# A change to a kernel

A Trainium2 kernel in raw Bass. Each change is traced through the code before it is run; then its result is given, and at the end why.

## The inputs

From the reference program:

~~~python
D_MODEL = 1024
BATCH = 1
SEQ = 1024
DEPTH = 1
DEC_BATCH = 8
DEC_SEQ = 4
PAST_LEN = 4096
PAGE_SIZE = 128
N_META = 16
MIX_WIDTH = D_MODEL
GLA_HEADS = 4
GLA_DV = MIX_WIDTH // 2 // GLA_HEADS
GLA_DK = GLA_DV // 2
GLA_GATE_RANK = 16
GLA_TAU = 16.0
GLA_CHUNK = 64
MLA_HEADS = 8
MLA_DV = MIX_WIDTH // 2 // MLA_HEADS
MLA_NOPE = 64
MLA_ROPE = 32
MLA_Q_LORA = 384
MLA_KV_LORA = 256
MLA_SCALE = (MLA_NOPE + MLA_ROPE) ** -0.5
ROPE_BASE = 10000.0
Q_BLOCK = 128
D_FF = 2816
CONV_W = 3
DN_ALPHA = (2.0 * DEPTH) ** 0.25
DN_BETA = (8.0 * DEPTH) ** -0.25
NORM_EPS = 1e-5
NEG_INF = -1e30
IN_SIZES = (GLA_HEADS * GLA_DK, GLA_HEADS * GLA_DK, GLA_HEADS * GLA_DV, GLA_HEADS * GLA_DV,
            GLA_GATE_RANK, MLA_Q_LORA, MLA_KV_LORA, MLA_ROPE)
IN_OFFSETS = tuple(int(o) for o in np.cumsum(IN_SIZES)[:-1])
IN_COLS = int(sum(IN_SIZES))
V_START = 2 * GLA_HEADS * GLA_DK
V_END = V_START + GLA_HEADS * GLA_DV
kernel_name = 'hymba_gla_mla_deepnorm_step'
~~~

The reference program's inputs, by name, type and shape:

~~~text
x_prompt: float32 [1, 1024, 1024]
x_sample: float32 [8, 4, 1024]
cache_ckv: float32 [320, 128, 256]
cache_krope: float32 [320, 128, 32]
page_table: int32 [8, 32]
state_gla: float32 [8, 4, 64, 128]
state_conv: float32 [8, 2, 2816]
meta_tokens: float32 [16, 1024]
ln_emb_g: float32 [1024]
ln_emb_b: float32 [1024]
w_in: float32 [1024, 2224]
w_gate_up: float32 [16, 256]
b_gate: float32 [256]
gla_norm_g: float32 [128]
mla_q_norm_g: float32 [384]
mla_kv_norm_g: float32 [256]
w_uq: float32 [384, 768]
w_uk: float32 [256, 512]
w_uv: float32 [256, 512]
w_o: float32 [1024, 1024]
ln1_g: float32 [1024]
ln1_b: float32 [1024]
w_ffn_in: float32 [1024, 5632]
conv_w: float32 [3, 2816]
conv_b: float32 [2816]
w_down: float32 [2816, 1024]
ln2_g: float32 [1024]
ln2_b: float32 [1024]
~~~

## The kernel

This version passes the check below. Parts that the changes do not touch are left out, as marked.

~~~python
from contextlib import ExitStack
import numpy as np
import concourse.bass as bass
from concourse import mybir
ALU = mybir.AluOpType
ACT = mybir.ActivationFunctionType
AX = mybir.AxisListType
F32 = mybir.dt.float32
F32R = mybir.dt.float32r
I32 = mybir.dt.int32
P = 128
D = 1024
KC = D // P
SEQ = 1024
N_META = 16
DEC_B, DEC_T = 8, 4
NS = DEC_B * DEC_T
T = NS + N_META + SEQ
ROWS0 = NS + N_META
NT = 1 + SEQ // P
# ... lines 21 to 23 left out
GH, GK, GV, RANK = 4, 64, 128, 16
TAU = 16.0
CH = 64
MH, NOPE, ROPE, VD = 8, 64, 32, 64
QD = NOPE + ROPE
QL, KVL = 384, 256
MLA_SCALE = QD ** -0.5
DFF = 2816
FC = DFF // P
ALPHA = 2.0 ** 0.25
EPS = 1e-5
NEG = -1e30
# ... lines 36 to 43 left out
C_ID, C_COS, C_SIN, C_CM, C_SN, C_SEG = 0, 128, 272, 416, 544, 608
C_N = 624
V_ROWS = {"q_norm": 0, "b_gate": 3, "gla_norm": 5, "conv_w": 6, "conv_b": 72}
V_N = 94
def shape_constants():
# ... lines 49 to 72 left out
    g[:, P:] = (q // CH == k // CH) & (q <= k)
    s = np.ones((P, T), np.float32)
    s[:, list(range(0, NS, DEC_T)) + [NS] + list(range(ROWS0, T, CH))] = 0.0
# ... lines 76 to 80 left out
def build(nc, ins, outs):
    with ExitStack() as ctx:
        base = 16512
        limit = 229344 - base
        def at(name, shape, off, dt=F32):
            n = int(np.prod(shape[1:])) * 4
            assert off + n <= limit, (name, off, n, limit)
            return nc.alloc_sbuf_tensor_at(name, list(shape), dt, offset=base + off)
        def sem(name):
            return ctx.enter_context(nc.semaphore(name))
        ps = ctx.enter_context(nc.psum_tensor("ps", [P, 8, 512], F32))
        consts = at("consts", [P, C_N], 0)
# ... lines 93 to 101 left out
        E0 = 14688
        ident = consts[:, C_ID:C_ID + P]
        O_RING, O_DECAY, O_QG = E0 + 68608, E0 + 101376, E0 + 118528
        O_V, O_GATE, O_ZT = E0 + 135680, E0 + 154112, E0 + 172544
# ... lines 106 to 108 left out
        w_raw = [at(f"w_raw{i}", [P, KC, 256], o) for i, o in enumerate(W_AT)]
        w_lo = [at(f"w_lo{i}", [P, KC, 256], o, F32R) for i, o in enumerate(W_AT)]
        w_hi = [at(f"w_hi{i}", [P, KC, 256], o + 8192, F32R) for i, o in enumerate(W_AT)]
        qg = at("qg", [P, 2, T], O_QG)
        kg = at("kg", [P, 2, T], O_QG + 8576)
        v_t = at("v_t", [P, NT, 512], O_V)
        gate_t = at("gate_t", [P, NT, 512], O_GATE)
        zt = at("zt", [P, NT, ZT], O_ZT)
        qlat = at("qlat", [P, 2, DEC_B, MH, DEC_T], 5440)
        qrs = at("qrs", [QD, DEC_B, MH, DEC_T], 7488)
        krs = at("krs", [QD, NS], 8512)
        mrow = at("mrow", [P, NT, 4], 8640)
        rsum = at("rsum", [P, 4, 2], 8800)
# ... lines 122 to 151 left out
        group_done = sem("group_done")
# ... lines 153 to 155 left out
        def dve_settle(ins):
            steps["dve"] += 1
            ins.then_inc(dve_step, 1)
            nc.vector.wait_ge(dve_step, steps["dve"])
# ... lines 160 to 169 left out
            nc.tensor.matmul(out, ah, bh, start=start, stop=False)
            nc.tensor.matmul(out, ah, bl, start=False, stop=False)
            return nc.tensor.matmul(out, al, bh, start=False, stop=stop)
# ... lines 173 to 179 stand in the diff
        groups = [(s, i) for i in TILES for s in (0, 1)]
        for s in range(2, len(SLABS)):
            if SLABS[s][0] in "qk":
                groups += [(s, (m, n)) for m in range(2) for n in range(3)]
            else:
                groups += [(s, i) for i in TILES]
        last_group = {s: max(n for n, (t, _) in enumerate(groups) if t == s) for s in range(len(SLABS))}
        MMB = 6
        def load_x(sp, i):
# ... lines 189 to 191 left out
            if i == 0:
                sp.dma_start(xs[0][0:NS, :], ins["x_sample"].rearrange("b t d -> (b t) d")).then_inc(x_loaded[0], 16)
                sp.dma_start(xs[0][NS:ROWS0, :], ins["meta_tokens"]).then_inc(x_loaded[0], 16)
# ... lines 195 to 198 left out
        def load_w(sp, s):
            if s > S_TAIL:
                sp.wait_ge(group_done, last_group[W_SLOT.index(W_SLOT[s]) if W_TURN[s] == 1 else s - 2] + 1)
            _, c, n = SLABS[s]
            sp.dma_start(w_raw[W_SLOT[s]][:, :, 0:n],
                         ins["w_in"][:, c:c + n].rearrange("(k p) n -> p k n", p=P)).then_inc(w_loaded[W_SLOT[s]], 16)
        def w_hi_act(act, s):
            n, slot = SLABS[s][2], W_SLOT[s]
            act.wait_ge(w_loaded[slot], 16 * (W_TURN[s] + 1))
            nc.scalar.activation(w_hi[slot][:, :, 0:n], w_raw[slot][:, :, 0:n], ACT.Copy).then_inc(w_hi_done, 1)
        def w_lo_dve(dve, s):
            n, slot = SLABS[s][2], W_SLOT[s]
            dve.wait_ge(w_hi_done, s + 1)
            nc.vector.tensor_tensor(w_lo[slot][:, :, 0:n], w_raw[slot][:, :, 0:n],
                                    w_hi[slot][:, :, 0:n].bitcast(F32), ALU.subtract).then_inc(w_split, 1)
        def sp_ab(sp):
# ... lines 215 to 221 left out
            sp.dma_start(kvg[:, :], ins["mla_kv_norm_g"].rearrange("(a d) -> a d", a=1).broadcast_to((P, KVL))).then_inc(const_loaded, 16)
# ... lines 223 to 241 left out
        def norm_stats(j, n, x):
            st = stat[0:n, 16 * j:16 * j + 12].rearrange("p (a s) -> p a s", a=2)
            nc.vector.bn_stats(st[:, 0, :], x[:, 0:512])
            dve_settle(nc.vector.bn_stats(st[:, 1, :], x[:, 512:1024]))
            return nc.vector.bn_aggr(stat[0:n, 16 * j + 12:16 * j + 14], stat[0:n, 16 * j:16 * j + 12])
        def norm_rstd(j, n):
            r = stat[0:n, 16 * j + 14:16 * j + 15]
            pool_settle(nc.gpsimd.tensor_scalar(r, stat[0:n, 16 * j + 13:16 * j + 14], EPS, None, ALU.add))
            return nc.gpsimd.tensor_tensor(r, r, mhalf[0:n, 0:1], ALU.pow)
        def norm_apply(j, n, x):
            dve_settle(nc.vector.scalar_tensor_tensor(out=x, in0=x, scalar=stat[0:n, 16 * j + 12:16 * j + 13],
                                                      in1=lng[0:n, :], op0=ALU.subtract, op1=ALU.mult))
            return nc.vector.scalar_tensor_tensor(out=x, in0=x, scalar=stat[0:n, 16 * j + 14:16 * j + 15],
                                                  in1=lnb[0:n, :], op0=ALU.mult, op1=ALU.add)
        def dve_ab(dve):
# ... lines 257 to 278 left out
            nc.vector.tensor_scalar(pagef[:, :, :], ptab[:, :].unsqueeze(2).broadcast_to((DEC_B * N_PAGES // 4, 4, 32)), 32.0, None,
                                    mult).then_inc(pages_ready, 1)
            low_half(NT - 1)
            dve.wait_ge(turned, 2 * NT + 1)
            nc.vector.tensor_scalar(row_at[:, :], ps[:, 1, P:P + DEC_B * N_PAGES // 4], lane[:, 0:1], None, add).then_inc(pages_ready, 1)
# ... lines 284 to 286 left out
            dve.wait_ge(group_out, last_group[S_TAIL] + 1)
# ... lines 288 to 297 left out
            for i in range(NT):
# ... lines 299 to 301 left out
                nc.vector.scalar_tensor_tensor(out=x, in0=x, scalar=mrow[:, i, 3:4], in1=kvg[:, :],
                                               op0=ALU.mult, op1=ALU.mult).then_inc(rms_done, 1)
# ... lines 304 to 332 left out
        def products(dve):
            dve.wait_ge(group_out, last_group[S_K] + 1)
# ... lines 335 to 341 left out
            nc.vector.scalar_tensor_tensor(out=qg[:, :, :], in0=qg[:, :, :], scalar=GK ** -0.5, in1=t_e[:, :, :],
                                           op0=ALU.mult, op1=ALU.mult).then_inc(decayed, 1)
# ... lines 344 to 346 left out
        def pool_ab(pool):
            pool_settle(nc.gpsimd.memset(mhalf[:, :], -0.5))
            nc.gpsimd.memset(v_t[:, 0, :], 0.0).then_inc(v_zeroed, 1)
# ... lines 350 to 366 left out
            for c, n, kind in ((Z_C, KVL, "ckv"), (Z_R, ROPE, "krope")):
                pool.dma_start(outs[kind + "_sample"].rearrange("b t c -> (b t) c"), zt[0:NS, 0, c:c + n]).then_inc(latent_stored, 16)
                pool.dma_start(outs[kind + "_prompt"][0, 0:N_META, :], zt[NS:ROWS0, 0, c:c + n]).then_inc(latent_stored, 16)
                pool.dma_start(outs[kind + "_prompt"][0, N_META:, :].rearrange("(i p) c -> p i c", p=P),
                               zt[:, 1:, c:c + n]).then_inc(latent_stored, 16)
        def mm_group(pe, g):
# ... lines 373 to 390 left out
            last.then_inc(group_done, 1)
# ... lines 392 to 424 left out
        def turn_rank(pe, b):
            if b == 0:
                pe.wait_ge(group_out, last_group[0] + 1)
# ... lines 428 to 443 left out
        def act_ab(act):
            for t, name in ((lng, "ln_emb_g"), (lnb, "ln_emb_b")):
                act.dma_start(t[:, :], ins[name].rearrange("(a d) -> a d", a=1).broadcast_to((P, D))).then_inc(gain_loaded, 16)
            act.dma_start(consts[:, :], ins["c_f32"]).then_inc(table_c_loaded, 16)
            def out_group(g):
                s, what = groups[g]
                kind, cw, n = SLABS[s]
                act.wait_ge(group_done, g + 1)
# ... lines 452 to 461 left out
                else:
                    r = rows(what)
                    src = ps[0:r, bank, 0:n]
                    dst, c = {"v": (v_t, cw - W_V), "g": (gate_t, cw - W_G), "t": (zt, cw - W_TAIL)}[kind]
# ... lines 466 to 482 left out
            while g < len(groups):
# ... lines 484 to 489 left out
                elif g == last_group[S_TAIL]:
                    act.wait_ge(group_out, g + 1)
                    act.wait_ge(h_ready, NT)
                    for i in range(NT):
                        for j, (c, n) in enumerate(((Z_Q, QL), (Z_C, KVL))):
# ... lines 495 to 508 left out
        def rank_out(act, b):
            act.wait_ge(a_turned, b + 1)
            if b == 0:
                for i in range(XS):
                    act.wait_ge(h_stored[i], 16 * (3 if i == 0 else 2))
                nc.scalar.activation(aT[:, 0:ROWS0], ps[0:RANK, 0, 0:ROWS0], ACT.Copy)
                nc.scalar.activation(aT[:, ROWS0:432], ps[0:RANK, 0, P:512], ACT.Copy).then_inc(a_out, 1)
# ... lines 516 to 518 left out
        def logit_out(act, j):
# ... lines 520 to 524 left out
            nc.scalar.activation(t_x[:, m, c:c + n], ps[:, j % 2, 0:n], ACT.Identity,
                                 bias=vcol[:, V_ROWS["b_gate"] + m:V_ROWS["b_gate"] + m + 1]).then_inc(gate_out, 1)
        def log_gate(act, m):
            act.wait_ge(gate_out, 3 * m + 3)
            act_settle(nc.scalar.activation(t_a[:, m, :], t_x[:, m, :], ACT.Abs))
            act_settle(nc.scalar.activation(t_a[:, m, :], t_a[:, m, :], ACT.Exp, scale=-1.0))
            nc.scalar.activation(t_a[:, m, :], t_a[:, m, :], ACT.Ln, bias=1.0).then_inc(log_done, 1)
        def decays(act):
            act.wait_ge(offset_done, 1)
            nc.scalar.activation(t_b[:, :, :], t_b[:, :, :], ACT.Exp, scale=1 / TAU).then_inc(exp_done, 1)
            act.wait_ge(offset_done, 2)
            nc.scalar.activation(t_e[:, :, :], t_a[:, :, :], ACT.Exp, scale=1 / TAU).then_inc(exp_done, 1)
            act.wait_ge(exp_done, 2)
            nc.scalar.activation(t_a[:, :, :], t_a[:, :, :], ACT.Exp, scale=-1 / TAU).then_inc(exp_done, 1)
            for s0, run in zip((0, 8, 9), RUNS):
                n = (run[1] - run[0]) // run[2]
                for m in range(2):
                    last = nc.scalar.activation(ebl[:, m, s0:s0 + n], by_run(t_x, m, run)[:, :, run[2] - 1], ACT.Exp,
                                                scale=1 / TAU)
            act_settle(last)
            nc.scalar.activation(t_x[:, :, :], t_x[:, :, :], ACT.Exp, scale=1 / TAU).then_inc(exp_done, 1)
# ... lines 546 to 550 left out
        ptab = at("ptab", [DEC_B * N_PAGES // 4, 4], O_DECAY + 64, I32)
        pagef = at("pagef", [DEC_B * N_PAGES // 4, 4, 32], O_DECAY + 128)
        row_at = at("row_at", [P, DEC_B * N_PAGES // 4], 3520, I32)
        scanm = at("scanm", [P, T], O_GATE + 8576)
# ... lines 555 to 561 stand in the diff
        osb = [at(f"osb{i}", [P, 2, 2, GV], E0 + 8384 + 2048 * i) for i in range(2)]
        kdt = [at(f"kdt{i}", [P, 2, P], E0 + 12864 + 1024 * i) for i in range(2)]
        qbz = at("qbz", [P, 2, DEC_B, ROWS0], E0 + 14912)
        sq = at("sq", [P, GH, GV], E0 + 17984)
        orow = at("orow", [P, 2, 8], E0 + 20032)
        sst = [at(f"sst{i}", [P, 2, GV], E0 + 21440 + 1024 * i) for i in range(4)]
# ... lines 568 to 578 left out
        gla_zeroed = sem("gla_zeroed")
        att_done = sem("att_done")
        att_masked = sem("att_masked")
# ... lines 582 to 587 stand in the diff
        osb_ready = sem("osb_ready")
        osum_ready = sem("osum_ready")
        orstd_ready = sem("orstd_ready")
        og_ready = sem("og_ready")
        og_turned = sem("og_turned")
# ... lines 593 to 604 stand in the diff
        def pe_c(pe):
            pe.wait_ge(group_out, len(groups))
            pe.wait_ge(decayed, 1)
            def scores(i):
                r, c = rows(i), col0(i)
                if i >= 1:
                    pe.wait_ge(att_masked, 2 * i)
                for h in range(GH):
                    p = GK * (h % 2)
                    last = nc.tensor.matmul(ps[0:r, h % 2, P * (h // 2):P * (h // 2) + r],
                                            kg[p:p + GK, h // 2, c:c + r], qg[p:p + GK, h // 2, c:c + r],
                                            start=True, stop=True)
                last.then_inc(att_done, 1)
                if i >= 1:
                    pe.wait_ge(kdt_out, i)
                for m in range(2):
                    last = nc.tensor.transpose(ps[0:r, 6, P * m:P * m + P], kd[:, m, c:c + r], ident)
                last.then_inc(kd_turned, 1)
            def updates(i):
                pe.wait_ge(kdt_out, i + 1)
                for c in range(2):
                    if i >= 2:
                        pe.wait_ge(state_ready, 3 + 2 * (i - 2) + c)
                    for h in range(GH):
                        p = GK * (h % 2)
                        last = nc.tensor.matmul(ps[p:p + GK, 2 + c, P * (h // 2):P * (h // 2) + P],
                                                kdt[i % 2][CH * c:CH * c + CH, h // 2, p:p + GK],
                                                v_t[CH * c:CH * c + CH, i, P * h:P * h + P], start=True, stop=True)
                    last.then_inc(u_done, 1)
            def outputs(i):
                r, c0 = rows(i), col0(i)
                pe.wait_ge(att_masked, 2 * (i + 1))
# ... lines 637 to 657 stand in the diff
                pe.wait_ge(og_ready, i + 1)
                if i >= 1:
                    pe.wait_ge(og_out, i)
                for h in range(GH):
                    last = nc.tensor.transpose(ps[:, 7, P * h:P * h + r], osb[i % 2][0:r, h // 2, h % 2, :],
                                               ident[0:r, 0:r])
                last.then_inc(og_turned, 1)
            scores(0)
# ... lines 666 to 692 stand in the diff
                    turn(i - 2)
        def act_c(act):
            act.wait_ge(group_done, len(groups))
            def kdt_copy(i):
                r = rows(i)
                act.wait_ge(kd_turned, i + 1)
                if i == 0:
                    act.wait_ge(gla_zeroed, 1)
                if i >= 2:
                    act.wait_ge(u_done, 2 + 2 * (i - 2) if i > 2 else 2)
                nc.scalar.activation(kdt[i % 2][0:r, :, :], ps[0:r, 6, 0:256].rearrange("p (m k) -> p m k", m=2),
                                     ACT.Copy).then_inc(kdt_out, 1)
# ... lines 705 to 713 left out
            def og_copy(i):
                r, c = rows(i), col0(i)
                act.wait_ge(og_turned, i + 1)
                nc.scalar.activation(catT[:, 0:GH, c:c + r],
# ... lines 718 to 726 stand in the diff
                if 0 <= i - 2 < NT:
                    og_copy(i - 2)
        def dve_c(dve):
            dve.wait_ge(group_done, len(groups))
            dve_settle(nc.vector.memset(orow[:, :, :], 0.0))
            nc.vector.memset(att[0][:, :, :, :], 0.0).then_inc(gla_zeroed, 1)
            nc.vector.memset(att[1][:, :, :, :], 0.0).then_inc(gla_zeroed, 1)
            nc.vector.memset(qbz[:, :, :, :], 0.0).then_inc(gla_zeroed, 1)
            dve.wait_ge(gla_zeroed, 3)
            for m in range(2):
                for b in range(DEC_B):
                    last = nc.vector.tensor_copy(qbz[:, m, b, DEC_T * b:DEC_T * (b + 1)],
                                                 qb[:, m, DEC_T * b:DEC_T * (b + 1)])
            last.then_inc(gla_zeroed, 1)
            def mask(i):
                r = rows(i)
                dve.wait_ge(att_done, i + 1)
                if i >= 2:
                    dve.wait_ge(o_done, i - 1)
                g = gmask[0:r, (0 if i == 0 else P):(0 if i == 0 else P) + r]
                for h in range(2):
                    for m in range(2):
                        last = nc.vector.copy_predicated(att[i % 2][0:r, h, m, 0:r], g,
                                                         ps[0:r, h, P * m:P * m + r])
                    last.then_inc(att_masked, 1)
            def states(i):
                for c in range(2):
                    dve.wait_ge(u_done, 2 + 2 * (i - 1) + c + 1)
                    n = 2 * (i - 1) + c
                    if n >= 3:
                        dve.wait_ge(o_done, 1 + (n - 3) // 2 + 1)
                    for m in range(2):
                        last = nc.vector.scalar_tensor_tensor(
                            out=sst[(n + 1) % 4][:, m, :], in0=sst[n % 4][:, m, :], scalar=ebl[:, m, 9 + n:10 + n],
                            in1=ps[:, 2 + c, P * m:P * m + P], op0=mult, op1=add)
                    last.then_inc(state_ready, 1)
                    dve.wait_ge(state_ready, 2 + n + 1)
            def squares(i):
                r = rows(i)
                dve.wait_ge(osb_ready, 2 * (i + 1))
                x = osb[i % 2][0:r, :, :, :].rearrange("p m h e -> p (m h) e")
                if i >= 1:
                    dve.wait_ge(osum_ready, i)
                dve_settle(nc.vector.tensor_tensor(sq[0:r, :, :], x, x, mult))
                if i >= 2:
                    dve.wait_ge(og_ready, i - 1)
                nc.vector.tensor_reduce(orow[0:r, i % 2, 0:4], sq[0:r, :, :], AX.X, add).then_inc(osum_ready, 1)
                dve_settle(nc.vector.tensor_tensor(x, x, gate_t[0:r, i, :].rearrange("p (h e) -> p h e", h=GH), mult))
            def scale(i):
                r = rows(i)
                x = osb[i % 2][0:r, :, :, :].rearrange("p m h e -> p (m h) e")
                dve.wait_ge(orstd_ready, i + 1)
# ... lines 779 to 790 stand in the diff
                dve.wait_ge(u_done, m + 1)
# ... lines 792 to 808 stand in the diff
                pool.wait_ge(osum_ready, i + 1)
                pool_settle(nc.gpsimd.tensor_scalar(orow[0:r, i % 2, 4:8], orow[0:r, i % 2, 0:4], 1.0 / GV, EPS, mult, add))
                nc.gpsimd.tensor_tensor(orow[0:r, i % 2, 4:8], orow[0:r, i % 2, 4:8],
                                        mhalf[0:r, 0:4], ALU.pow).then_inc(orstd_ready, 1)
                if i == 0:
                    pool.wait_ge(state_ready, 2)
                    for m in range(2):
                        pool.dma_start(outs["gla_sample"][:, 2 * m:2 * m + 2, :, :].rearrange("b h d e -> (h d) b e"),
                                       s_in[:, m, :, :]).then_inc(state_stored, 16)
            pool.wait_ge(state_ready, 2 + 16)
            pool.dma_start(outs["gla_prompt"][0].rearrange("(m h) d e -> (h d) m e", m=2),
                           sst[16 % 4][:, :, :]).then_inc(state_stored, 16)
        qT = at("qT", [P, MH, T], E0)
        kT = at("kT", [P, MH, T], E0 + 34304)
        w_uq = at("w_uq_sb", [P, 3, MH, QD], E0 + 68608 + 17152)
        w_uqn = at("w_uqn", [P, 3, MH, NOPE], E0 + 102912)
        w_uqr = at("w_uqr", [P, 3, MH, ROPE], E0 + 102912 + 6144)
# ... lines 826 to 831 left out
        w_ukT = at("w_ukT", [NOPE, MH, 2, P], E0 + 161728)
        probs = [at(f"probs{i}", [P, N_META + SEQ], E0 + 117760 + 4160 * i) for i in range(2)]
# ... lines 834 to 839 stand in the diff
        prep_done = sem("prep_done")
        prep_act = sem("prep_act")
# ... lines 842 to 854 left out
        for g, key in enumerate(prep):
# ... lines 856 to 858 left out
        def out_of_psum(eng, key):
            eng.wait_ge(prep_act, act_at[index[key] + 1])
# ... lines 861 to 868 stand in the diff
            sp.dma_start(w_uv[:, :, :], ins["w_uv"].rearrange("(k p) n -> p k n", p=P)).then_inc(mla_loaded, 16)
            sp.dma_start(w_uk[:, :, :], ins["w_uk"].rearrange("(k p) n -> p k n", p=P)).then_inc(mla_loaded, 16)
        def pe_prep(pe):
            pe.wait_ge(og_out, NT)
            pe.wait_ge(mla_loaded, 48)
            for g, key in enumerate(prep):
# ... lines 875 to 885 left out
                elif kind in ("cq", "ckv"):
                    r = rows(i)
                    pe.wait_ge(rms_done, i + 1)
                    for j, (c, n) in enumerate([(Z_Q + P * k, P) for k in range(3)] if kind == "cq" else
# ... lines 890 to 927 left out
                                                    qT[0:NOPE, h, 0:NS], start=True, stop=True)
                last.then_inc(prep_done, 1)
        def act_prep(act):
            act.wait_ge(og_ready, NT)
            act.wait_ge(o_done, NT)
            act.wait_ge(state_stored, 48)
            for g, key in enumerate(prep):
                kind, i = key[0], key[1]
                if not ACT_N[kind]:
                    continue
                act.wait_ge(prep_done, g + 1)
# ... lines 939 to 959 left out
                else:
                    for c in range(2):
                        last = nc.scalar.activation(qlat[:, c, :, :, :].rearrange("p b h t -> p h b t"),
                                                    ps[:, bank, 256 * c:256 * c + 256]
                                                    .rearrange("p (h b t) -> p h b t", h=MH, b=DEC_B), ACT.Copy)
                last.then_inc(prep_act, 1)
        def dve_prep(dve):
            dve.wait_ge(og_out, NT)
            dve.wait_ge(state_stored, 48)
            dve.wait_ge(mla_loaded, 48)
            for k in range(3):
                for w, a, b in ((w_uqn, 0, NOPE), (w_uqr, NOPE, QD)):
                    last = nc.vector.tensor_scalar(w[:, k, :, :], w_uq[:, k, :, a:b],
                                                   vcol[:, V_ROWS["q_norm"] + k:V_ROWS["q_norm"] + k + 1], None, mult)
            last.then_inc(uq_scaled, 1)
            for g, key in enumerate(prep):
# ... lines 976 to 980 left out
                if kind == "ckv":
# ... lines 982 to 984 left out
                    last = nc.vector.tensor_copy(kT[NOPE:QD, :, c:c + r],
                                                 ps[0:ROPE, bank, 256:256 + r].unsqueeze(1).broadcast_to((ROPE, MH, r)))
# ... lines 987 to 996 left out
                elif kind == "qr":
# ... lines 998 to 1003 left out
                    cos = consts[0:r, C_COS + 16 * i:C_COS + 16 * i + 16].unsqueeze(1).broadcast_to((r, MH, 16))
                    sin = consts[0:r, C_SIN + 16 * i:C_SIN + 16 * i + 16].unsqueeze(1).broadcast_to((r, MH, 16))
                    for j, (a, b) in enumerate(((x1, cos), (x2, sin), (x2, cos), (x1, sin))):
                        last = nc.vector.tensor_tensor(rtmp[0:r, j, :, :], a, b, mult)
                    dve_settle(last)
                    nc.vector.tensor_tensor(qrot[i % 2][0:r, :, 0:16], rtmp[0:r, 0, :, :], rtmp[0:r, 1, :, :], sub)
                    last = nc.vector.tensor_tensor(qrot[i % 2][0:r, :, 16:32], rtmp[0:r, 2, :, :], rtmp[0:r, 3, :, :], add)
                last.then_inc(prep_dve, 1)
            out_of_psum(dve, prep[-1])
            nc.vector.tensor_copy(qrs[NOPE:QD, :, :, :].rearrange("p b h t -> p h b t"),
                                  qT[NOPE:QD, :, 0:NS].rearrange("p h (b t) -> p h b t", b=DEC_B))
# ... lines 1015 to 1028 left out
        att_jobs += [(t, p, 2 + 2 * (8 * p + n) + 1) for p in range(MH // 2) for n, t in enumerate(TILE_ORDER)]
        job_of_last = {k: j for j, (_, _, k) in enumerate(att_jobs)}
# ... lines 1031 to 1054 left out
        def pe_d(pe):
# ... lines 1056 to 1058 left out
            def scores(k):
                what, h = att_steps[k]
                if k >= 2:
                    pe.wait_ge(probs_done, k - 1)
                bank = 2 * (k % 2)
                if what == "tail":
                    for b in range(3):
                        w = 512 if b < 2 else N_META
                        for e in range(4):
                            o = ps[32 * e:32 * e + 32, bank + b, 0:w] if b < 2 else ps[32 * e:32 * e + 32, 6 + k, X_TAIL:X_TAIL + w]
                            hh = 4 * h + e
                            last = nc.tensor.matmul(o, qT[0:QD, hh, NS + POS_T:NS + POS_T + 32],
                                                    kT[0:QD, hh, NS + 512 * b:NS + 512 * b + w], start=True, stop=True)
                else:
                    c, n = NS + P * what, n_keys(k)
                    for b in range((n + 511) // 512):
                        w = min(512, n - 512 * b)
                        last = nc.tensor.matmul(ps[:, bank + b, 0:w], qT[0:QD, h, c:c + P],
                                                kT[0:QD, h, NS + 512 * b:NS + 512 * b + w], start=True, stop=True)
                last.then_inc(score_done, 1)
# ... lines 1079 to 1090 left out
            def values(j):
# ... lines 1092 to 1098 left out
                if what == "tail":
                    for e2, b in [(e2, b) for e2 in range(2) for b in range(SEQ // P + 1)]:
                        for e in (2 * e2, 2 * e2 + 1):
                            h = 4 * p + e
                            o = ps[VD * (e % 2):VD * (e % 2) + VD, bank, 32 * (e // 2):32 * (e // 2) + 32]
                            w, x = (v_h[:, b, VD * h:VD * h + VD], ptb[k % 3][:, b, 32 * e:32 * e + 32]) if b < SEQ // P else \
                                (v_tail[:, VD * h:VD * h + VD], pt_tail[k][:, 32 * e:32 * e + 32])
                            last = nc.tensor.matmul(o, w, x, start=b == 0, stop=b == SEQ // P)
                else:
                    for b in range(what + 1):
                        for e in range(2):
                            h = 2 * p + e
                            last = nc.tensor.matmul(ps[VD * e:VD * e + VD, bank, 0:P], v_h[:, b, VD * h:VD * h + VD],
                                                    ptb[(k - 1 + e) % 3][:, b, :], start=b == 0, stop=b == what)
                last.then_inc(pv_done, 1)
            scores(0)
            scores(1)
            for k in range(N_ATT + 1):
                if k + 2 < N_ATT:
                    scores(k + 2)
# ... lines 1119 to 1122 left out
        def act_d(act):
            act_prep(act)
            def exps(k):
# ... lines 1126 to 1131 left out
                last = nc.scalar.activation(probs[k % 2][:, 0:n], s[:, 0:n], ACT.Exp, bias=mx[:, k % 2, 2:3], scale=-1.0,
                                            accum_out=rsum[:, k % 4, 0:1])
                if what == "tail":
                    last = nc.scalar.activation(probs[k % 2][:, SEQ:SEQ + N_META], ps[:, 6 + k, X_TAIL:X_TAIL + N_META],
                                                ACT.Exp, bias=mx[:, k % 2, 2:3], scale=-1.0, accum_out=rsum[:, k % 4, 1:2])
                last.then_inc(probs_done, 1)
            def pt_out(k):
                for j, blocks in enumerate(pt_groups(k)):
# ... lines 1140 to 1164 left out
        def dve_d(dve):
            dve_prep(dve)
            def maxes(k):
# ... lines 1168 to 1174 left out
                if what == "tail":
                    x, t = s[:, POS_T:SEQ], ps[:, 6 + k, X_TAIL:X_TAIL + N_META]
                    c = wide[:, SEQ:SEQ + 32]
                    last = dve_settle(nc.vector.tensor_tensor(x, x, c[:, 0:SEQ - POS_T], add))
                    nc.vector.tensor_tensor_reduce(out=s[:, 0:n], in0=s[:, 0:n], in1=wide[:, 0:1].broadcast_to((P, n)),
                                                   scale=-MLA_SCALE, scalar=-NEG, op0=add, op1=ALU.min, accum_out=m[:, 0:1])
                    dve_settle(nc.vector.tensor_tensor_reduce(out=t, in0=t, in1=c[:, SEQ - POS_T:32], scale=-MLA_SCALE, scalar=-NEG,
                                                              op0=add, op1=ALU.min, accum_out=m[:, 1:2]))
                    last = nc.vector.tensor_tensor(m[:, 2:3], m[:, 0:1], m[:, 1:2], ALU.min)
                else:
                    last = nc.vector.tensor_tensor_reduce(out=s[:, 0:n], in0=s[:, 0:n], in1=wide[:, SEQ - n:SEQ], scale=-MLA_SCALE,
                                                          scalar=-NEG, op0=add, op1=ALU.min, accum_out=m[:, 2:3])
                last.then_inc(max_done, 1)
            def pt_out(k):
                for j, blocks in enumerate(pt_groups(k)):
# ... lines 1190 to 1198 left out
            def row_sums(j):
                what, p, k = att_jobs[j]
                dve.wait_ge(probs_done, k + 1)
                if j >= 2:
# ... lines 1203 to 1213 stand in the diff
                dve.wait_ge(pv_done, j + 1)
                dve.wait_ge(r_out, j + 1)
                bank = 6 + j % 2
                if what == "tail":
                    for e in range(2):
                        a = slice(VD * e, VD * e + VD)
                        last = nc.vector.tensor_tensor(
                            catT[a, GH + 2 * p:GH + 2 * p + 2, NS + SEQ:T],
                            ps[a, bank, 0:64].rearrange("p (a q) -> p a q", a=2)[:, :, 16:32],
                            rb[j % 2][a, :].rearrange("p (a b q) -> p a b q", a=2, b=2)[:, :, e, 16:32], mult)
                else:
                    c = NS + P * what
                    last = nc.vector.tensor_tensor(catT[:, GH + p, c:c + P], ps[:, bank, 0:P], rb[j % 2][:, :], mult)
# ... lines 1227 to 1239 left out
        SLOTS = 3
        SETS = DEC_B // 4 * N_PAGES // 4
# ... lines 1242 to 1244 left out
        ring_r = [at(f"ring_r{i}", [P, 4, P], E0 + o)
                  for i, o in enumerate((126080, 128128, 130752, 132800, 135104, 137152, 169920, 191680, 193728))]
        pastT = [at(f"pastT{i}", [P, 4, 2, 512], o) for i, o in enumerate((E0 + 32768, E0 + 139200))]
        pastr = [at(f"pastr{i}", [QD, 4, 512], o) for i, o in enumerate((E0 + 117760, E0 + 155584))]
# ... lines 1249 to 1251 left out
        olT = at("olT", [P, 2, DEC_B, MH, DEC_T], E0 + 109056)
        sst_m = at("sst_m", [P, 18, 5], E0 + 111104)
        M_MAX, M_NEG, M_ALPHA, M_SUM, M_L = range(5)
# ... lines 1255 to 1329 left out
        def pe_e(pe):
            wait_group_out(pe, pt_base[-1] - 1)
            pe.wait_ge(o_out, N_JOBS)
            def turn_set(z):
                slot = z % SLOTS
                pe.wait_ge(set_loaded[slot], 64 * (z // SLOTS + 1))
# ... lines 1336 to 1344 left out
            def scores(k):
                g, s, z = s_steps[k]
                if k >= 2:
                    pe.wait_ge(sprob_done, k - 1)
                bank = 4 + k % 2
                n = NS if s is None else 512
                if s is not None:
                    wait_turn_out(pe, N_TURN * z + 8)
                    wait_turn_out(pe, N_TURN * z + 7)
                for c in range(3):
                    for b in range(4):
                        bb = 4 * g + b
                        q = (qlat[:, c, bb, :, :] if c < 2 else qrs[NOPE:QD, bb, :, :]).rearrange("p h t -> p (h t)")
                        if s is None:
                            x = ckvT[:, c, 0:NS] if c < 2 else krs[NOPE:QD, :]
                        else:
                            x = pastT[z % 2][:, b, c, :] if c < 2 else pastr[z % 2][NOPE:QD, b, :]
                        last = nc.tensor.matmul(ps[32 * b:32 * b + 32, bank, 0:n], q, x, start=c == 0, stop=c == 2)
                last.then_inc(ss_done, 1)
# ... lines 1364 to 1425 left out
        def act_e(act):
# ... lines 1427 to 1430 left out
            def exps(k):
# ... lines 1432 to 1439 left out
                nc.scalar.activation(sprob[k % 2][:, 0:n], ps[:, 4 + k % 2, 0:n], ACT.Exp, bias=sst_m[:, k, M_NEG:M_NEG + 1],
                                     scale=MLA_SCALE, accum_out=sst_m[:, k, M_SUM:M_SUM + 1]).then_inc(sprob_done, 1)
# ... lines 1442 to 1473 left out
        def dve_e(dve):
            dve.wait_ge(o_out, N_JOBS)
            dve.wait_ge(latent_stored, 96)
            def maxes(k):
# ... lines 1478 to 1487 left out
                nc.vector.tensor_scalar(sst_m[:, k, M_NEG:M_NEG + 1], m, -MLA_SCALE, None, mult).then_inc(smax_done, 1)
            def accumulate(k):
# ... lines 1490 to 1507 left out
                if s == 7:
                    dve_settle(nc.vector.reciprocal(sst_m[:, k, M_SUM:M_SUM + 1], l))
                    nc.vector.tensor_scalar(o, o, sst_m[:, k, M_SUM:M_SUM + 1], None, mult).then_inc(so_scaled, 1)
# ... lines 1511 to 1542 left out
        def sp_f(sp):
# ... lines 1544 to 1546 left out
            for t, name in ((lng, "ln1_g"), (lnb, "ln1_b")):
                sp.dma_start(t[:, :], ins[name].rearrange("(a d) -> a d", a=1).broadcast_to((P, D))).then_inc(gain_loaded, 16)
# ... lines 1549 to 1723 left out
        def act_g(act):
# ... lines 1725 to 1733 left out
            def body(c, more):
# ... lines 1735 to 1748 left out
                nc.scalar.activation(conv[:, :], ext[:, 2:2 + LC], ACT.Identity, bias=vcol[:, bass.ds(c + V_ROWS["conv_b"], 1)],
                                     scale=vcol[:, bass.ds(c + V_ROWS["conv_w"] + 2 * FC, 1)]).then_inc(tap_done, 1)
# ... lines 1751 to 1763 left out
        def dve_g(dve):
# ... lines 1765 to 1767 left out
            def body(c, more):
# ... lines 1769 to 1788 left out
                nc.vector.tensor_tensor(g[:, 0, 716:T], conv[:, EXT + 684:EXT + 1040], ps[:, 5, 0:356], mult).then_inc(g_done, 1)
# ... lines 1790 to 1836 left out
        def sp_h(sp):
            sp.wait_ge(f_used, 2 * FC)
            for t, name in ((lng, "ln2_g"), (lnb, "ln2_b")):
                sp.dma_start(t[:, :], ins[name].rearrange("(a d) -> a d", a=1).broadcast_to((P, D))).then_inc(gain_loaded, 16)
# ... lines 1841 to 1881 left out
        def dve_h(dve):
            def tile_sum(j):
# ... lines 1884 to 1888 left out
                nc.vector.scalar_tensor_tensor(out=x, in0=x, scalar=ALPHA,
                                               in1=ps[0:r, b:b + 2, :].rearrange("p b c -> p (b c)"),
                                               op0=mult, op1=add).then_inc(y_summed, 1)
# ... lines 1892 to 1923 left out
        def pe_h(pe):
            for m, (g, k) in enumerate(h_steps):
# ... lines 1926 to 1948 left out
        def pool_h(pool):
            for j, i in enumerate(h_tiles):
# ... lines 1951 to 2012 left out
        def _(pool):
# ... lines 2014 to 2016 left out
            pool_f(pool)
            pool_g(pool)
            pool_h(pool)
            for i in range(XS):
                pool.wait_ge(h_stored[i], 16 * (3 if i == 0 else 2))
            pool.wait_ge(state_stored, 48)
            pool.wait_ge(latent_stored, 96 + 32)
            nc.gpsimd.drain().then_inc(end, 1)
_INS = ["x_prompt", "x_sample", "cache_ckv", "cache_krope", "page_table", "state_gla", "state_conv", "meta_tokens",
        "ln_emb_g", "ln_emb_b", "w_in", "w_gate_up", "b_gate", "gla_norm_g", "mla_q_norm_g", "mla_kv_norm_g",
        "w_uq", "w_uk", "w_uv", "w_o", "ln1_g", "ln1_b", "w_ffn_in", "conv_w", "conv_b", "w_down", "ln2_g", "ln2_b"]
_OUTS = {"y_prompt": (1, SEQ, D), "y_sample": (DEC_B, DEC_T, D), "ckv_prompt": (1, N_META + SEQ, KVL),
         "krope_prompt": (1, N_META + SEQ, ROPE), "gla_prompt": (1, GH, GK, GV), "conv_prompt": (1, 2, DFF),
         "ckv_sample": (DEC_B, DEC_T, KVL), "krope_sample": (DEC_B, DEC_T, ROPE),
         "gla_sample": (DEC_B, GH, GK, GV), "conv_sample": (DEC_B, 2, DFF)}
def kernel(**inputs):
# ... lines 2033 to 2039 left out
    ins = {n[3:]: nc.dram_tensor(n, a.shape, _mybir.dt.from_np(a.dtype), kind="ExternalInput").ap()
# ... lines 2041 to 2045 left out
~~~

## The check

Each version is built for the chip and then run in the instruction-level simulator with its race detector on. The run must end, and the outputs must be finite and agree with the reference within bounds. A version can fail by a data race, a semaphore race, a deadlock, NaN or inf, wrong values, a read of memory that it has not written, or a refusal by the build. The simulator fills memory that was never written with NaN and refuses most reads of bytes that still belong to an earlier tile.

## Change 1, to the kernel above

~~~diff
--- before.py
+++ after.py
@@ -173,7 +173,7 @@
         SLABS = [("t", W_TAIL, 230), ("t", W_TAIL + 230, 230), ("t", W_TAIL + 460, 228),
                  ("q", W_Q, 256), ("k", W_K, 256), ("v", W_V, 256), ("v", W_V + 256, 256),
                  ("g", W_G, 256), ("g", W_G + 256, 256)]
-        W_SLOT = (0, 1, 2, 0, 1, 0, 1, 0, 1)
+        W_SLOT = (0, 1, 2, 1, 0, 1, 0, 1, 0)
         W_TURN = (0, 0, 0, 1, 1, 2, 2, 3, 3)
         S_TAIL, S_Q, S_K, S_G = 2, 3, 4, 7
         TILES = list(range(1, NT)) + [0]
@@ -555,7 +555,7 @@
         aT = at("aT", [RANK, T], O_GATE + 12864)
         wgu = at("wgu", [RANK, 256], 5440)
         qb, kd = t_x, t_b
-        s_in = at("s_in", [P, 2, DEC_B, GV], E0 + 47168)
+        s_in = at("s_in", [P, 2, DEC_B, GV], E0 + 93184)
         vz = [at(f"vz{i}", [ROWS0, 9, 2, GV], o) for i, o in enumerate((E0 + 30016, E0 + 55360))]
         catT = at("catT", [P, KC, T], E0 + 68608)
         att = [at(f"att{i}", [P, 2, 2, P], E0 + 4288 + 2048 * i) for i in range(2)]
@@ -582,6 +582,7 @@
         kd_turned = sem("kd_turned")
         kdt_out = sem("kdt_out")
         vz_ready = sem("vz_ready")
+        vz_act = sem("vz_act")
         u_done = sem("u_done")
         state_ready = sem("state_ready")
         o_done = sem("o_done")
@@ -593,12 +594,13 @@
         og_out = sem("og_out")
         state_stored = sem("state_stored")
         mult, add, sub = ALU.mult, ALU.add, ALU.subtract
+        U_BANKS = ((2, 3, 7), (4, 5, 6))
         RUNS = ((0, NS, DEC_T), (NS, ROWS0, N_META), (ROWS0, T, CH))
         def by_run(t, m, run):
             a, b, n = run
             return t[:, m, a:b].rearrange("p (c t) -> p c t", t=n)
         def sp_c(sp):
-            sp.wait_ge(group_done, len(groups))
+            sp.wait_ge(group_done, last_group[7] + 1)
             for m in range(2):
                 sp.dma_start(s_in[:, m, :, :], ins["state_gla"][:, 2 * m:2 * m + 2, :, :]
                              .rearrange("b h d e -> (h d) b e")).then_inc(gla_loaded, 16)
@@ -637,21 +639,25 @@
                 if i >= 1:
                     pe.wait_ge(osb_ready, 2 * i)
                     pe.wait_ge(state_ready, 2 + 2 * (i - 1) + 1)
-                for h in range(GH):
-                    p, m = GK * (h % 2), h // 2
-                    bank, o = 4 + h % 2, P * (h // 2)
-                    nc.tensor.matmul(ps[0:r, bank, o:o + GV], att[i % 2][:, h % 2, m, 0:r],
-                                     v_t[:, i, P * h:P * h + P], start=True, stop=False)
+                for m in range(2):
+                    o = P * m
+                    for e in range(2):
+                        nc.tensor.matmul(ps[0:r, 4 + e, o:o + GV], att[i % 2][:, e, m, 0:r],
+                                         v_t[:, i, P * (2 * m + e):P * (2 * m + e) + P], start=True, stop=False)
                     if i == 0:
                         for b in range(DEC_B):
-                            last = nc.tensor.matmul(ps[0:ROWS0, bank, o:o + GV], qbz[p:p + GK, m, b, :],
-                                                    s_in[p:p + GK, m, b, :], start=False, stop=b == DEC_B - 1)
+                            for e in range(2):
+                                p = GK * e
+                                last = nc.tensor.matmul(ps[0:ROWS0, 4 + e, o:o + GV], qbz[p:p + GK, m, b, :],
+                                                        s_in[p:p + GK, m, b, :], start=False, stop=b == DEC_B - 1)
                     else:
                         for c in range(2):
                             slot = (2 * (i - 1) + c) % 4
-                            last = nc.tensor.matmul(ps[CH * c:CH * c + CH, bank, o:o + GV],
-                                                    qb[p:p + GK, m, c0 + CH * c:c0 + CH * c + CH],
-                                                    sst[slot][p:p + GK, m, :], start=False, stop=True)
+                            for e in range(2):
+                                p = GK * e
+                                last = nc.tensor.matmul(ps[CH * c:CH * c + CH, 4 + e, o:o + GV],
+                                                        qb[p:p + GK, m, c0 + CH * c:c0 + CH * c + CH],
+                                                        sst[slot][p:p + GK, m, :], start=False, stop=True)
                 last.then_inc(o_done, 1)
             def turn(i):
                 r = rows(i)
@@ -666,27 +672,31 @@
             pe.wait_ge(gla_zeroed, 4)
             pe.wait_ge(gla_loaded, 64)
             outputs(0)
-            pe.wait_ge(kdt_out, 1)
+            scores(1)
             for m in range(2):
-                pe.wait_ge(vz_ready, m + 1)
-                if m == 1:
+                if m == 0:
+                    pe.wait_ge(vz_ready, 1)
+                else:
+                    pe.wait_ge(vz_act, 1)
                     pe.wait_ge(osb_ready, 2)
-                for hh in range(2):
-                    p = GK * hh
-                    for s0, n in ((0, 4), (4, 4), (8, 1)):
-                        last = nc.tensor.matmul(
-                            ps[p:p + GK, 3 * m + s0 // 4, 0:n * GV],
-                            kdt[0][0:ROWS0, m, p:p + GK],
-                            vz[m][:, s0:s0 + n, hh, :], start=True, stop=True)
+                    pe.wait_ge(kdt_out, 2)
+                for j, (s0, n) in enumerate(((0, 4), (4, 4), (8, 1))):
+                    for hh in range(2):
+                        p = GK * hh
+                        last = nc.tensor.matmul(ps[p:p + GK, U_BANKS[m][j], 0:n * GV], kdt[0][0:ROWS0, m, p:p + GK],
+                                                vz[m][:, s0:s0 + n, hh, :], start=True, stop=True)
                 last.then_inc(u_done, 1)
             for i in range(1, NT + 2):
+                if 2 <= i < NT:
+                    if i == 2:
+                        pe.wait_ge(state_ready, 2)
+                    scores(i)
+                if 1 <= i - 1 < NT:
+                    outputs(i - 1)
                 if i < NT:
                     if i == 1:
-                        pe.wait_ge(state_ready, 2)
-                    scores(i)
+                        pe.wait_ge(state_ready, 1)
                     updates(i)
-                if 1 <= i - 1 < NT:
-                    outputs(i - 1)
                 if i == 1:
                     turn(0)
                 if 1 <= i - 2 < NT:
@@ -718,9 +728,14 @@
                                      ps[:, 7, :].rearrange("p (h t) -> p h t", h=GH)[:, :, 0:r], ACT.Identity,
                                      scale=vcol[:, V_ROWS["gla_norm"]:V_ROWS["gla_norm"] + 1]).then_inc(og_out, 1)
             kdt_copy(0)
+            for s in range(9):
+                last = nc.scalar.activation(vz[1][:, s, :, :].rearrange("p h e -> p (h e)"), v_t[0:ROWS0, 0, 256:512],
+                                            ACT.Identity, scale=consts[0:ROWS0, C_SEG + s:C_SEG + s + 1])
+            last.then_inc(vz_act, 1)
             o_copy(0)
+            kdt_copy(1)
             for i in range(1, NT + 2):
-                if i < NT:
+                if 2 <= i < NT:
                     kdt_copy(i)
                 if 1 <= i - 1 < NT:
                     o_copy(i - 1)
@@ -779,12 +794,11 @@
                 nc.vector.tensor_tensor(x, x, orow[0:r, i % 2, 4:8].unsqueeze(2).broadcast_to((r, GH, GV)),
                                         mult).then_inc(og_ready, 1)
             mask(0)
-            for m in range(2):
-                for s in range(9):
-                    last = nc.vector.tensor_scalar(vz[m][:, s, :, :].rearrange("p h e -> p (h e)"),
-                                                   v_t[0:ROWS0, 0, 256 * m:256 * m + 256],
-                                                   consts[0:ROWS0, C_SEG + s:C_SEG + s + 1], None, mult)
-                last.then_inc(vz_ready, 1)
+            for s in range(9):
+                last = nc.vector.tensor_scalar(vz[0][:, s, :, :].rearrange("p h e -> p (h e)"), v_t[0:ROWS0, 0, 0:256],
+                                               consts[0:ROWS0, C_SEG + s:C_SEG + s + 1], None, mult)
+            last.then_inc(vz_ready, 1)
+            mask(1)
             squares(0)
             dve.wait_ge(o_done, 1)
             for m in range(2):
@@ -792,17 +806,18 @@
                 for b in range(DEC_B):
                     nc.vector.scalar_tensor_tensor(
                         out=s_in[:, m, b, :], in0=s_in[:, m, b, :], scalar=ebl[:, m, b:b + 1],
-                        in1=ps[:, 3 * m + b // 4, GV * (b % 4):GV * (b % 4) + GV], op0=mult, op1=add)
-                nc.vector.tensor_copy(sst[0][:, m, :], ps[:, 3 * m + 2, 0:GV]).then_inc(state_ready, 1)
+                        in1=ps[:, U_BANKS[m][b // 4], GV * (b % 4):GV * (b % 4) + GV], op0=mult, op1=add)
+                nc.vector.tensor_copy(sst[0][:, m, :], ps[:, U_BANKS[m][2], 0:GV]).then_inc(state_ready, 1)
             dve.wait_ge(state_ready, 2)
             scale(0)
-            for i in range(1, NT + 1):
+            states(1)
+            for i in range(2, NT + 1):
                 if i < NT:
                     mask(i)
+                squares(i - 1)
+                if i < NT:
                     states(i)
-                if i >= 2:
-                    squares(i - 1)
-                    scale(i - 1)
+                scale(i - 1)
         def pool_c(pool):
             for i in range(NT):
                 r = rows(i)
@@ -834,6 +849,7 @@
         ptb = [at(f"ptb{i}", [P, SEQ // P, P], E0 + 157632 + 4096 * i) for i in range(3)]
         pt_tail = [at(f"pt_tail{i}", [N_META, P], E0 + 116224 + 512 * i) for i in range(2)]
         wide = at("wide", [P, SEQ + 32], E0 + 102912)
+        rinv = at("rinv", [P, 2], 8960)
         rs = [at(f"rs{i}", [P, P], 9536 + 512 * i) for i in range(2)]
         rb = [at(f"rb{i}", [P, P], 10560 + 512 * i) for i in range(2)]
         mla_loaded = sem("mla_loaded")
@@ -861,8 +877,7 @@
             if dve_at[index[key] + 1]:
                 eng.wait_ge(prep_dve, dve_at[index[key] + 1])
         def sp_d(sp):
-            sp.wait_ge(u_done, 2)
-            sp.wait_ge(state_ready, 2)
+            sp.wait_ge(state_stored, 32)
             sp.dma_start(w_uq[:, :, :, :], ins["w_uq"].rearrange("(k p) (h d) -> p k h d", p=P, d=QD)).then_inc(mla_loaded, 16)
             sp.wait_ge(og_ready, NT)
             sp.wait_ge(kdt_out, NT)
@@ -1203,11 +1218,13 @@
                     dve.wait_ge(pv_done, j - 1)
                 if what == "tail":
                     dve_settle(nc.vector.tensor_tensor(rsum[:, k, 0:1], rsum[:, k, 0:1], rsum[:, k, 1:2], add))
-                    last = nc.vector.reciprocal(rs[j % 2][:, :], rsum[:, k, 0:1].broadcast_to((P, P)))
+                    dve_settle(nc.vector.reciprocal(rinv[:, 0:1], rsum[:, k, 0:1]))
+                    last = nc.vector.tensor_copy(rs[j % 2][:, :], rinv[:, 0:1].broadcast_to((P, P)))
                 else:
                     a = (k - 1) % 4
-                    last = nc.vector.reciprocal(rs[j % 2][:, :].rearrange("p (e v) -> p e v", e=2),
-                                                rsum[:, a:a + 2, 0:1].broadcast_to((P, 2, VD)))
+                    dve_settle(nc.vector.reciprocal(rinv[:, :], rsum[:, a:a + 2, 0]))
+                    last = nc.vector.tensor_copy(rs[j % 2][:, :].rearrange("p (e v) -> p e v", e=2),
+                                                 rinv[:, :].unsqueeze(2).broadcast_to((P, 2, VD)))
                 last.then_inc(rs_ready, 1)
             def o_copy(j):
                 what, p, k = att_jobs[j]
~~~

### Trace

1. Hunks in order.
- W_SLOT: slabs 3..8 swap ring slots 0 and 1.
- s_in moves to E0+93184.
- New semaphore vz_act.
- U_BANKS = (2,3,7),(4,5,6); sp_c waits for slab 7 only.
- outputs: m outside, e inside, banks 4/5.
- PE: scores(1) hoisted, update banks changed, loop reordered.
- ACT: builds vz[1], kdt_copy(1) hoisted.
- DVE: builds vz[0] only, mask(1) and states(1) hoisted, loop reordered.
- rinv at 8960; sp_d waits `state_stored, 32`; row_sums inverts [P,1] or [P,2], then broadcasts by copy.

2. Slots. load_w for s=3 (slot 1, turn 1) uses `W_SLOT.index(1)`=1, so last_group[1]+1. s=4 uses index 0. s=5..8 use s-2 = 3..6, with slots 1,0,1,0, each the previous owner. The w_loaded counts 16*(turn+1) rise 32, 48, 64 per slot. Consistent.

3. s_in bytes: 2·8·128·4 = 8192, so E0+93184..101376. The ring is E0+68608..101376. W_AT is left out; two 16384-byte slots in that order put w_hi[1] exactly there. Does slab 8 still use it? Slab 8 is in slot 0 and slab 7 in slot 1, and `group_done, last_group[7] + 1` covers PE's last read. The other 32 counts of gla_loaded come from left-out code, so an intermediate wait on them cannot be judged.

4. catT spans E0+68608..102912 and overlaps s_in. og_copy writes chunks 0..3, ending at 85760. Chunks 4..7 are written from phase D on, after dve_prep's `state_stored, 48`. Closed.

5. Start of PE. scores(0); outputs(0) into banks 4/5; scores(1) waits att_masked 2 and kdt_out 1, which replaces the removed kdt_out wait, and writes banks 0, 1, 6. The m=0 updates wait vz_ready 1 and write 2, 3, 7; their earlier group use ended at `group_out, len(groups)`. The m=1 updates wait vz_act, osb_ready 2 (banks 4/5 read out) and kdt_out 2 (bank 6 read out). All three banks are covered.

6. Who feeds these? ACT: kdt_copy(0), vz[1], o_copy(0), kdt_copy(1). DVE: mask(0), vz[0], mask(1), squares(0). mask(1) needs att_done 2 from scores(1), which needs only mask(0) and kdt_copy(0). kdt_copy(1) needs kd_turned 2, already issued before the updates. No cycle.

7. vz[1] is now ACT's. It reads v_t tile 0, ACT's own earlier output; is that settled? kdt_copy(0) waits kd_turned 1, and PE had waited `group_out, len(groups)` before that. consts is ordered by PE's use of ident. Target E0+55360..64576 lay in the earlier matmul input area, finished by act_c's group_done wait. A [48,1] fp32 scale on Identity is legal.

8. i=1 on PE: state_ready 1, then updates(1) into banks 2/3. DVE raises 1 after reading banks 2, 3, 7 for m=0. DVE may still read 4, 5, 6 for m=1: disjoint banks. turn(0) writes bank 7 after og_ready 1, which scale(0) raises after both state copies.

9. i=2: state_ready 2 precedes scores(2), so bank 6 is free. outputs(1) waits att_masked 4, osb_ready 2, state_ready 3, and reads sst slots 0 and 1. updates(2) waits kdt_out 3 and state_ready 3, then 4. kdt_copy(2) waits u_done 2, the last use of kdt[0].

10. DVE: states(1) needs u_done 3, 4 from updates(1). Then mask(2), squares(1) (osb_ready 4 from outputs(1), issued before updates(2)), states(2) (u_done 5, 6; n=3 needs o_done 2), scale(1). PE's outputs(2) needs state_ready 5 from states(2). Middle trip i=3: n=5 overwrites slot 2 after o_done 3, exactly outputs(2). Last: PE i=9 does outputs(8), turn(7), i=10 turn(8); DVE i=9 does squares(8), scale(8). The final state_ready is 18, as pool expects. No circular wait.

11. outputs accumulation. In each bank the m=0 columns finish before the m=1 `start=True` clears bits, and e=0/e=1 are in different banks, so no open group loses its bits. The neighbouring row tiles p=0 and p=64 now target different banks; by the Trainium skill's PSUM page, different row tiles may not write one bank at once, so the interleave separates them more than before. The last matmul carries the increment, and matmuls complete in order.

12. Sample updates: hh pairs write partitions 0..63 and 64..127 of one bank from the same rows; different column tiles, and start clears only the quadrants written. U_BANKS reads on DVE: b//4 gives entries 0 and 1, and entry 2 the final run. These match j.

13. rinv: 8 bytes at 8960; rsum ends at 8832, rs begins at 9536. Whether a left-out small tile lies there is not visible. Each reciprocal is settled before the copy; the tail reads only column 0, just written. For k odd, a = 0 or 2, so a:a+2 is in range. The next overwrite follows a DVE wait that covers the copy: the settled `rsum` sum in the tail, otherwise `o_copy`'s wait for `pv_done`. Values equal the former reciprocals.

14. sp_d. w_uq spans E0+85760..94976 and overlaps s_in from 93184. Its load must follow the m=0 gla_sample store. `state_stored, 32` counts both gla_sample stores, but pool's third DMA adds 16 to the same semaphore after only `state_ready, 18`. Could its engine increments fill the 32 while a sample store is still reading? The Trainium skill's DMA page warns of exactly this for DMAs in flight sharing one semaphore. Nothing printed makes pool wait for the first two stores, and SP's wait is not ordered before the third. So this is formally open.

15. Weight of step 14: the sample stores are issued after state_ready 2, while the third needs sixteen more state updates across eight tiles, each with matmuls, masks and norms. In an actual run 32 arrives well before the third starts. All three come from one Pool queue. Whether a detector objects to this late increment is not settled by the code. If it does, the kind is C, or B on w_uq against the s_in read.

16. Forecast: banks, slots, counts and loop order all close. The riskiest access is w_uq's load over s_in, closed in practice by `sp.wait_ge(state_stored, 32)` but only weakly against the third store. A pass is more likely than not, with a semaphore race as the main alternative.

Verdict before the run: it passes the check (chance of passing: 62 in 100).

### Result

The version failed with a semaphore race.

~~~text
SemaphoreRace: Pool (I-12494) increments semaphore 159:state_stored from 32 to 48 and is not ordered after SP (I-272)'s wait for it >= 32, which can be met by Pool (I-12459) (incremented it to 16), Pool (I-12460) (incremented it to 32) and also by Pool (I-12460) (incremented it to 32) and this update: on hardware the wait may pass after either.
~~~

## Trying a fix

Step 14 found it: Pool's I-12494, the `gla_prompt` store, raises `state_stored` from 32 to 48, unordered with SP's I-272 wait for 32. The store must follow the two counted increments, so Pool itself has to wait for 32 before issuing it; SP's wait keeps guarding `s_in`.

~~~diff
--- before.py
+++ after.py
@@ -832,4 +832,5 @@
                                        s_in[:, m, :, :]).then_inc(state_stored, 16)
             pool.wait_ge(state_ready, 2 + 16)
+            pool.wait_ge(state_stored, 32)
             pool.dma_start(outs["gla_prompt"][0].rearrange("(m h) d e -> (h d) m e", m=2),
                            sst[16 % 4][:, :, :]).then_inc(state_stored, 16)
~~~

Pool's new wait places the third increment after both increments that SP counts, so the wait for 32 can only mean that both sample stores have ended. Those stores need nothing later than `state_ready` 2, so no cycle arises, and the total stays 48. What remains is a fault that the first message hid, perhaps at the new addresses of `s_in` or `rinv`, whose neighbours are partly left out, or at an intermediate wait on `gla_loaded`. Chance of passing: 85 in 100.

The patched version passed the check.

The pass confirms that Pool's added wait orders the `gla_prompt` increment after both counted ones; the patched version was not run on a chip. The patch cures the fault. It gives up any overlap of that store, and of Pool's later work, with unfinished `gla_sample` stores. A semaphore of its own for the `gla_prompt` store, with the waits for 48 adjusted, would avoid that. No hunk was proven alone.

## Why change 1 failed

A wait below the total of a semaphore that DMAs raise in equal steps, as here, is safe only if each uncounted increment is ordered after that wait or after the increments it counts. Before the change every printed wait on `state_stored` asked for all 48, and `sp_d` waited on `u_done` and `state_ready`.

A chip is exposed too. By the Trainium skill's DMA page, early engine completions of a later DMA can fill the count, so `w_uq` could overwrite `s_in` while a late engine still reads it.

The trace in hindsight. Step 14 found the exact wait, the third increment and the page's hazard, but left it "formally open". Step 15 then went wrong: "In an actual run 32 arrives well before the third starts." That takes likely timing for ordering. It also treated the checker's view as unknown ("Whether a detector objects to this late increment is not settled by the code"), although a wait that two different sets of increments can meet is itself the fault, whatever the timing of the run. The remark that all three stores come from one Pool queue does not order their increments for this wait either. Setting 32 against the sum 3 × 16 = 48, with the third store ordered neither after SP's wait nor after the completion of the first two, would have settled the forecast. Step 16's "closed in practice" repeats the error.

Step 11 also misstates the old code. Its state matmuls already used `bank, o = 4 + h % 2, P * (h // 2)`, so p=0 and p=64 had different banks before the change; the new loop order does not create that separation. That slip hides no fault.

To carry over. When a change adds a wait below a semaphore's final total, or adds an increment to a semaphore that has such a wait, list every increment and require each one that the wait does not count to be ordered after that wait or after the increments that it counts. A long expected delay between DMAs that share the semaphore is not such an edge.
